# A change to a kernel

A Trainium2 kernel in Tile. Each change is traced through the code before it is run; then its result is given, and at the end why.

## The inputs

From the reference program:

~~~python
D_MODEL = 1024
BATCH = 1
SEQ = 512
DEPTH = 2
GRID_W = 64
CTX_LEN = 256
N_ADA = 9
EPS = 1e-6
NEG_INF = -1e30
ROPE_BASE = 10000.0
D_FF = ((8 * D_MODEL // 3 + 127) // 128) * 128
HEAD_DIM = 64
NA_HEADS = 4
NA_WIN_ROWS = 8
NA_WIN_COLS = 16
NA_QBLOCK_COLS = 16
NA_KBLOCK_COLS = 32
D_A = NA_HEADS * HEAD_DIM
GM_GROUPS = 4
GM_WIDTH = 64
GM_CHUNK = 128
D_B = GM_GROUPS * GM_WIDTH
DA_HEADS = 4
DA_QK_DIM = 64
DA_V_DIM = 2 * DA_QK_DIM
DA_QBLOCK = 128
D_C = DA_HEADS * DA_V_DIM
D_QK_C = DA_HEADS * 2 * DA_QK_DIM
D_MIX = D_A + D_B + D_C
SPLIT_SIZES = (D_A, D_A, D_A, D_B, D_B, D_QK_C, D_QK_C, D_C)
SPLIT_POINTS = (D_A, 2 * D_A, 3 * D_A, 3 * D_A + D_B, 3 * D_A + 2 * D_B,
                3 * D_A + 2 * D_B + D_QK_C, 3 * D_A + 2 * D_B + 2 * D_QK_C)
D_IN = 3 * D_A + 2 * D_B + 2 * D_QK_C + D_C
kernel_name = "hybrid_natten_gmlp_diffattn_dit_block"
_first_inputs = setup_inputs
_narrow_inputs = setup_inputs
~~~

The reference program's inputs, by name, type and shape:

~~~text
x: float32 [1, 512, 1024]
c: float32 [1, 1024]
ctx: float32 [1, 256, 1024]
c_ctx: float32 [1024]
w_ada: float32 [2, 1024, 9216]
b_ada: float32 [2, 9216]
ffn1_w1: float32 [2, 1024, 2816]
ffn1_w3: float32 [2, 1024, 2816]
ffn1_w2: float32 [2, 2816, 1024]
w_in: float32 [2, 1024, 2816]
w_out: float32 [2, 1024, 1024]
na_rpb: float32 [2, 4, 15, 31]
gm_ws: float32 [2, 4, 128, 128]
gm_bs: float32 [2, 4, 128]
gm_norm: float32 [2, 4, 64]
da_lq1: float32 [2, 64]
da_lk1: float32 [2, 64]
da_lq2: float32 [2, 64]
da_lk2: float32 [2, 64]
da_subln: float32 [2, 128]
ffn2_w1: float32 [2, 1024, 2816]
ffn2_w3: float32 [2, 1024, 2816]
ffn2_w2: float32 [2, 2816, 1024]
final_norm: float32 [1024]
~~~

## The kernel

This version passes the check below. Parts that the changes do not touch are left out, as marked.

~~~python
import math
from contextlib import ExitStack
import numpy as np
import concourse.bass as bass
import concourse.tile as tile
from concourse import mybir
from concourse._compat import with_exitstack
from concourse.masks import make_identity
F32 = mybir.dt.float32
F32R = mybir.dt.float32r
AF = mybir.ActivationFunctionType
ALU = mybir.AluOpType
AX = mybir.AxisListType
PSUM = bass.MemoryType.PSUM
DRAM = bass.MemoryType.DRAM
P = 128
D = 1024
NK = D // P
DFF = 2816
NF = DFF // P
LAT = 512
CTX = 256
TOK = LAT + CTX
DEPTH = 2
NH = 4
GRID = 64
EPS = 1e-6
NEG = -1e30
UB = 6
UW = UB * P
AW = 512
NADA = 9 * NK
LEAD = 2 * NK
OFF = {"qa": 0, "ka": 256, "va": 512, "ub": 768, "vb": 1024, "qd": 1280, "kd": 1792, "vd": 2304}
KC0 = [min(max(16 * j - 8, 0), GRID - 32) for j in range(4)]
CL = (0, LAT, 0)
CC = (LAT, CTX, 1)
CLA = (0, 256, 0)
CLB = (256, 256, 0)
GROUPS = [[0, 1]] + [list(range(a, a + 4)) for a in range(2, NF, 4)]
def ffn_steps():
    seq = [("up2", [0, 1])]
    nxt = 2
    for g in GROUPS:
        while nxt <= min(g[-1] + 1, NF - 1):
            seq.append(("up", [nxt]))
            nxt += 1
        seq.append(("down", g))
    return seq
def att_blocks(l):
    c0 = {n: o // P for n, o in OFF.items()}
    seq = []
    for k in range(NK):
        seq += [("win", l, 0, k, c0["va"]), ("win", l, 0, k, c0["va"] + 1)]
        seq += [("win", l, 0, k, c0["qa"]), ("win", l, 0, k, c0["ka"])]
    def nat(name, i):
        return [("win", l, 0, k, c0[name] + 2 * i + j) for k in range(NK) for j in range(2)]
    def col(name, i):
        return [("win", l, 0, k, c0[name] + i) for k in range(NK)]
    seq += nat("vb", 0) + col("ub", 0) + col("ub", 1) + col("qa", 1) + col("ka", 1)
    for h in range(NH):
        if h % 2 == 0:
            seq += nat("vd", h // 2)
        seq += col("kd", h) + col("qd", h)
    for part in (range(0, 4), range(4, NK)):
        for d in range(NK):
            seq += [("wout", l, 0, k, d) for k in part]
    return seq
def stream_order():
    order = []
    for l in range(DEPTH):
        for which in (1, 2):
            for kind, ffs in ffn_steps():
                if kind == "up2":
                    for k in range(NK):
                        for ff in ffs:
                            order += [("w1", l, which, k, ff), ("w3", l, which, k, ff)]
                elif kind == "up":
                    for w in ("w1", "w3"):
                        order += [(w, l, which, k, ffs[0]) for k in range(NK)]
                else:
                    for d in range(NK):
                        order += [("w2", l, which, ff, d) for ff in ffs]
# ... lines 84 to 86 left out
ORDER = stream_order()
POS = {b: i for i, b in enumerate(ORDER)}
NU = -(-len(ORDER) // UB)
class Weights:
    def __init__(self, nc, big, rawp, src):
        self.nc, self.big, self.rawp, self.src = nc, big, rawp, src
        self.raw, self.tiles = {}, {}
        self.dma_at = self.conv_at = self.cur = 0
        self.ahead_by = 4
    def _dma(self, u):
        while self.dma_at <= min(u, NU - 1):
            t = self.rawp.tile([P, UW], F32, name="wraw", tag="raw")
            self.nc.sync.dma_start(out=t, in_=self.src[self.dma_at])
            self.raw[self.dma_at] = t
            self.dma_at += 1
    def _conv(self, u):
        nc = self.nc
        while self.conv_at <= min(u, NU - 1):
            self._dma(self.conv_at + 2)
            raw = self.raw.pop(self.conv_at)
            t = self.big.tile([P, 2, UW], F32R, name="w", tag="T6")
            nc.scalar.activation(t[:, 0], raw, AF.Copy)
            nc.gpsimd.tensor_tensor(t[:, 1], raw, t[:, 0].bitcast(F32), ALU.subtract)
            self.tiles[self.conv_at] = t
            self.conv_at += 1
    def ahead(self, limit=None):
        if self.conv_at <= self.cur + (self.ahead_by if limit is None else limit):
            self._conv(self.conv_at)
    def get(self, key, n=1):
        i = POS[key]
        u, o = divmod(i, UB)
        self.cur = max(self.cur, u)
        self._conv(u)
        t = self.tiles[u]
        return t[:, 0, o * P : (o + n) * P], t[:, 1, o * P : (o + n) * P]
@with_exitstack
def trunk(ctx: ExitStack, tc, a, out):
    nc = tc.nc
    big = ctx.enter_context(tc.tile_pool(name="big", bufs=27))
    rawp = ctx.enter_context(tc.tile_pool(name="rawp", bufs=5))
    tmpp = ctx.enter_context(tc.tile_pool(name="tmpp", bufs=6))
    accp = ctx.enter_context(tc.tile_pool(name="accp", bufs=2))
    cst = ctx.enter_context(tc.tile_pool(name="cst", bufs=1))
    sml = ctx.enter_context(tc.tile_pool(name="sml", bufs=4))
    psA = ctx.enter_context(tc.tile_pool(name="psA", bufs=2, space=PSUM))
    psB = ctx.enter_context(tc.tile_pool(name="psB", bufs=4, space=PSUM))
    drp = ctx.enter_context(tc.tile_pool(name="drp", bufs=1, space=DRAM))
    ctx.enter_context(tc.manual_schedule())
    def t6(shape, dt, name):
        return big.tile(shape, dt, name=name, tag="T6")
    def tmp(n, name="tmp"):
        return tmpp.tile([P, n], F32, name=name, tag="tmp")
    def bank(shape=(P, 512), name="bk"):
        return psB.tile(list(shape), F32, name=name, tag="B")
    def banks(name="bks"):
        return psA.tile([P, 2, 512], F32, name=name, tag="A")
    def small(n, name):
        return sml.tile([P, n], F32, name=name, tag=name)
    def f(ap):
        return ap.bitcast(F32)
    def touch(func):
        nc.scalar.activation(spare, ones[:, 0:1], func)
    def split(hi, lo, src, scale=None):
        if scale is None:
            nc.scalar.activation(hi, src, AF.Copy)
            nc.vector.tensor_tensor(lo, src, f(hi), ALU.subtract)
        else:
            nc.scalar.activation(hi, src, AF.Copy, scale=scale)
            nc.vector.scalar_tensor_tensor(lo, src, scale, f(hi), ALU.mult, ALU.subtract)
    def mm3(o, s, m, first, last):
        nc.tensor.matmul(o, s[0], m[0], start=first, stop=False)
        nc.tensor.matmul(o, s[0], m[1], start=False, stop=False)
        nc.tensor.matmul(o, s[1], m[0], start=False, stop=last)
    def pair(t, cols, rows=slice(None)):
        return t[rows, 0, cols], t[rows, 1, cols]
    ident = cst.tile([P, P], F32, name="ident")
    make_identity(nc, ident)
    ones = cst.tile([P, P], F32, name="ones")
    nc.vector.memset(ones, 1.0)
    spare = cst.tile([P, 1], F32, name="spare")
    mhalf = cst.tile([P, 24], F32, name="mhalf")
    nc.vector.memset(mhalf, -0.5)
    cT = cst.tile([P, NK, 2], F32, name="cT")
    cpad = tmp(NK * 32, "cpad").rearrange("p (k w) -> p k w", w=32)
    nc.vector.memset(cpad, 0.0)
    sel = cst.tile([P, 2], F32, name="sel")
    nc.vector.tensor_reduce(sel, ident.rearrange("p (j w) -> p w j", w=32)[:, 0:2], AX.X, ALU.add)
    cB = cst.tile([P, 2, 2, AW], F32, name="cB")
    part = cst.tile([P, NK, 4], F32, name="part")
    bada = cst.tile([P, DEPTH, 72], F32, name="bada")
    modT = [cst.tile([P, 72, 2], F32, name=f"modT{l}") for l in range(DEPTH)]
    s1 = [cst.tile([P, 3, NK, 2], F32, name=f"s1_{l}") for l in range(DEPTH)]
    gt = [cst.tile([P, 3, NK, 2], F32, name=f"gt_{l}") for l in range(DEPTH)]
    fin = cst.tile([P, NK], F32, name="fin")
    subg = cst.tile([P, DEPTH], F32, name="subg")
    lam = cst.tile([P, DEPTH], F32, name="lam")
    nc.sync.dma_start(out=cT, in_=a["cT"])
    nc.sync.dma_start(out=bada, in_=a["badaT"])
    class Ada:
        def __init__(self):
            self.units = [(l, n) for l in range(DEPTH) for n in range(NADA)][LEAD:]
            self.at = self.dma_at = 0
            self.raw = {}
            self.done = {(0, m) for m in range(2)}
        def fetch(self, u):
            while self.dma_at <= min(u, len(self.units) - 1):
                l, n = self.units[self.dma_at]
                t = t6([P, 3, AW], F32, "araw")
                nc.sync.dma_start(out=t[:, 0:2], in_=a["wadaT"][l, n])
                self.raw[self.dma_at] = t
                self.dma_at += 1
        def unit(self):
            if self.at >= len(self.units):
                return
            l, n = self.units[self.at]
            self.fetch(self.at)
            raw = self.raw.pop(self.at)
            self.at += 1
            for v in range(2):
                for h in range(2):
                    nc.vector.tensor_tensor_reduce(
                        out=raw[:, 2],
                        in0=raw[:, h],
                        in1=cB[:, v, h],
                        op0=ALU.mult,
                        op1=ALU.add,
                        scale=1.0,
                        scalar=0.0,
                        accum_out=part[:, n % NK, 2 * v + h : 2 * v + h + 1],
                    )
            if n % NK == NK - 1:
                m = n // NK
                sums = small(2 * NK, "asum")
                halves = part.rearrange("p c (v h) -> p c v h", h=2)
                s2 = sums.rearrange("p (c v) -> p c v", v=2)
                nc.vector.tensor_tensor(s2, halves[:, :, :, 0], halves[:, :, :, 1], ALU.add)
                self.store(l, NK * m, NK, sums)
                self.done.add((l, m))
        def store(self, l, c0, n, src):
            nc.vector.tensor_tensor(
                modT[l][:, c0 : c0 + n, :],
                src.rearrange("p (c v) -> p c v", v=2),
                bada[:, l, c0 : c0 + n, None].to_broadcast([P, n, 2]),
                ALU.add,
            )
        def need(self, l, m):
            while (l, m) not in self.done:
                self.unit()
            self.derive(l, m, 0, NK)
        def derive(self, l, m, k0, n):
            src = modT[l][:, 8 * m + k0 : 8 * m + k0 + n, :]
            if m % 3 == 1:
                nc.vector.tensor_scalar(s1[l][:, m // 3, k0 : k0 + n], src, 1.0, None, ALU.add)
            elif m % 3 == 2:
                nc.vector.tensor_scalar(gt[l][:, m // 3, k0 : k0 + n], src, 1.0 if m == 5 else 0.5, None, ALU.mult)
    ada = Ada()
    W = Weights(nc, big, rawp, a["wst"])
    X = [None] * 4
    def xs(d, ch):
        return X[d // 2][:, d % 2, ch[0] : ch[0] + ch[1]]
    class Norm:
        def __init__(self, ch):
            self.ch = ch
            self.acc = accp.tile([P, ch[1]], F32, name="acc", tag="acc")
            self.n, self.sq = 0, None
        def add(self, src):
            n = self.ch[1]
            if self.n == 0:
                nc.scalar.activation(self.acc, src, AF.Square)
            else:
                sq = tmp(n, "sq")
                nc.scalar.activation(sq, src, AF.Square)
                self.push()
                self.sq = sq
            self.n += 1
        def push(self):
            if self.sq is not None:
                nc.vector.tensor_tensor(self.acc, self.acc, self.sq, ALU.add)
                self.sq = None
        def root(self, count):
            self.push()
            nt = self.ch[1] // P
            self.bc = ps = bank(name="bc")
            for t in range(nt):
                nc.tensor.matmul(ps[:, t : t + 1], self.acc[:, t * P : (t + 1) * P], ones[:, 0:1], start=True, stop=True)
            self.rs = rstd(ps[:, 0:nt], nt, count)
        def spread(self):
            spread(self.rs, self.ch[1] // P, self.bc)
    def rstd(src, n, count):
        ms = small(24, "ms")
        nc.vector.tensor_scalar(ms[:, 0:n], src, 1.0 / count, EPS, ALU.mult, ALU.add)
        rs = small(24, "rs")
        nc.gpsimd.tensor_tensor(rs[:, 0:n], ms[:, 0:n], mhalf[:, 0:n], ALU.pow)
        return rs
    def diag(rs, n, c0=0):
        dg = tmp(512, "dg")
        nc.vector.tensor_tensor(
            dg[:, 0 : n * P].rearrange("p (t q) -> p t q", q=P),
            ident[:, None, :].to_broadcast([P, n, P]),
            rs[:, c0 : c0 + n, None].to_broadcast([P, n, P]),
            ALU.mult,
        )
        return dg
    def spread(rs, n, ps):
        dg = diag(rs, n)
        nc.tensor.matmul(ps[:, 0 : n * P], ones, dg[:, 0 : n * P], start=True, stop=True)
        return ps
    def norm_gen(nm, xn, l, sub, run=NK):
        c0, n, v = nm.ch
        nm.root(D)
        yield
        nm.spread()
        yield
        sh = [modT[l][:, 24 * sub + k, v : v + 1] for k in range(NK)]
        last = None
        def low(k, val):
            hi, lo = pair(xn[k], slice(c0, c0 + n))
            nc.vector.scalar_tensor_tensor(lo, val, sh[k], f(hi), ALU.add, ALU.subtract)
        for k in range(NK):
            val = tmp(n, "val")
            nc.vector.scalar_tensor_tensor(val, xs(k, nm.ch), s1[l][:, sub, k, v : v + 1], nm.bc[:, 0:n], ALU.mult, ALU.mult)
            nc.scalar.activation(xn[k][:, 0, c0 : c0 + n], val, AF.Identity, bias=sh[k])
            if last is not None:
                low(*last)
                yield
            last = (k, val)
            if k % run == run - 1:
                low(*last)
                last = None
                yield
    def drain(g):
        for _ in g:
            pass
    class Prep:
        def __init__(self, chs, l=None, sub=None):
            self.chs, self.l, self.sub = chs, l, sub
            if l is not None:
                ada.need(l, 3 * sub)
                ada.need(l, 3 * sub + 1)
                self.xn = new_xn()
            self.gens = []
        def start(self, nm):
            nm.push()
            self.gens.append(norm_gen(nm, self.xn, self.l, self.sub))
        def tick(self, seg, step):
            for c, g in enumerate(self.gens):
                n = 0
                if len(self.chs) > 2:
                    n = step in (1, 6) if seg == c + 1 else seg == c + 2
                elif c == 0:
                    n = (0, 1, 0, 0, 1, 1, 1, 1)[step] if seg == 1 else 2
                elif seg == 2:
                    n = (0, 0, 0, 1, 0, 1, 4, 4)[step]
                for _ in range(n):
                    next(g, None)
        def finish(self, c):
            drain(self.gens[c])
    PACE, PACE0 = (0, 1, 1), (2, 1, 1)
    def up_tail(ps1, ps3, n, g, c0):
        s = tmp(n, "silu")
        nc.scalar.activation(s, ps1, AF.Silu)
        nc.vector.tensor_tensor(s, s, ps3, ALU.mult)
        hi, lo = pair(g, slice(c0, c0 + n))
        split(hi, lo, s)
    def up2_gen(l, which, ffs, ch, xn, G):
        c0, n, v = ch
        ps = [banks("up") for _ in ffs]
        touch(AF.Silu)
        for k in range(NK):
            for i, ff in enumerate(ffs):
                for w in range(2):
# ... lines 358 to 369 left out
    def up_gen(l, which, ff, ch, xn, G):
        c0, n, v = ch
        if n > 256:
            ps = banks("up")
        else:
            ps = bank((P, 2, 256), "upc")
        for w in range(2):
            for k in range(NK):
                mm3(
                    ps[:, w, 0:n],
                    W.get((("w1", "w3")[w], l, which, k, ff)),
                    pair(xn[k], slice(c0, c0 + n)),
                    k == 0,
                    k == NK - 1,
                )
                if k % 4 == 3:
                    W.ahead()
                    if w and k == NK - 1:
                        up_tail(ps[:, 0, 0:n], ps[:, 1, 0:n], n, G[ff], c0)
                    yield
    def gate_add(ps, l, sub, d, ch):
        x = xs(d, ch)
        nc.vector.scalar_tensor_tensor(x, ps, gt[l][:, sub, d, ch[2] : ch[2] + 1], x, ALU.mult, ALU.add)
    def down_gen(l, which, ffs, ch, G, nm):
        c0, n, v = ch
        sub = 0 if which == 1 else 2
        for d in range(NK):
            ps = bank(name="dn")
            for i, ff in enumerate(ffs):
                mm3(
                    ps[:, 0:n],
                    W.get(("w2", l, which, ff, d)),
                    pair(G[ff], slice(c0, c0 + n)),
                    i == 0,
                    i == len(ffs) - 1,
                )
            W.ahead()
            gate_add(ps[:, 0:n], l, sub, d, ch)
            if nm is not None:
                nm.add(xs(d, ch))
            yield
    def new_xn():
        return [t6([P, 2, TOK], F32R, "xn") for _ in range(NK)]
    def ffn(l, which, whole, prep, after, per, late=None):
        sub = 0 if which == 1 else 2
        G = {}
        W.ahead_by = 4
        xn, chs = prep.xn, prep.chs
        hooks = NF - 2 + len(GROUPS) - 1
        stop = min(ada.at + (4 if late else 0) + per[0] + (per[1] + per[2]) * hooks, len(ada.units))
        def more(n):
            for _ in range(n):
                if ada.at < stop:
                    ada.unit()
            ada.fetch(min(ada.at + 1, stop - 1))
        for kind, ffs in ffn_steps():
            if kind == "up2":
                for ff in ffs:
                    G[ff] = t6([P, 2, TOK], F32R, "g")
                for c, ch in enumerate(chs):
                    seg = len(chs) + c
                    if c == 0 or late is not None:
                        for step, _ in enumerate(up2_gen(l, which, ffs, ch, xn, G)):
                            if step < NK:
                                prep.tick(seg, step)
                            if c and step % 2:
                                more(1)
                        if c == 0 and late is not None:
                            G[2] = t6([P, 2, TOK], F32R, "g")
                            for step, _ in enumerate(up_gen(l, which, 2, ch, xn, G)):
                                prep.tick(0, step)
                    else:
                        prep.finish(c)
                        for i, ff in enumerate(ffs):
                            for step, _ in enumerate(up_gen(l, which, ff, ch, xn, G)):
                                prep.tick(seg, 4 * i + step)
                if late is not None:
                    late()
                more(per[0])
            elif kind == "up":
                begun = ffs[0] in G
                if not begun:
                    G[ffs[0]] = t6([P, 2, TOK], F32R, "g")
                for ch in whole[1:] if begun else whole:
                    drain(up_gen(l, which, ffs[0], ch, xn, G))
                    more(per[1 if ch is CL else 2])
            elif ffs[-1] < NF - 1:
                if ffs[0] == 0:
                    ada.need(l, 3 * sub + 2)
                for ch in whole:
                    drain(down_gen(l, which, ffs, ch, G, None))
                    more(per[1 if ch is CL else 2])
                for ff in ffs:
                    del G[ff]
            else:
                xn.clear()
                nxt = after()
                for c, ch in enumerate(nxt.chs):
                    nm = Norm(ch)
                    for step, _ in enumerate(down_gen(l, which, ffs, ch, G, nm)):
                        nxt.tick(c, step)
                    nxt.start(nm)
                return nxt
    class Filler:
        def __init__(self):
            self.queue, self.timed, self.done = [], [], set()
            self.cur = None
            self.credit, self.ratio = 0.0, 1.0
        def add(self, tag, gen):
            self.queue.append((tag, gen))
        def step(self):
            for t in list(self.timed):
                t[0] -= 1
# ... lines 483 to 485 left out
            if self.cur is None:
                if not self.queue:
                    return None
                self.cur = self.queue.pop(0)
            cost = next(self.cur[1], None)
            if cost is None:
                self.done.add(self.cur[0])
# ... lines 493 to 495 left out
        def until(self, tag):
            while tag not in self.done:
                self.step()
        def spend(self, cost):
            self.credit += cost * self.ratio
            while self.credit > 0:
                c = self.step()
                if c is None:
                    return
                self.credit -= c
        def later(self, n, fn):
            self.timed.append([n, fn])
        def finish(self):
            while self.step() is not None or self.timed:
                pass
    def attention(l, prep, after):
        xn = prep.xn
        both = l < DEPTH - 1
        W.ahead_by = 2
        lam_init = 0.8 - 0.6 * math.exp(-0.3 * l)
        xsave = drp.tile([4, P, 2, TOK], F32, name=f"xsave{l}")
        msave = drp.tile([4, P, 2, TOK], F32, name=f"msave{l}")
        vsave = drp.tile([LAT, 2, 256], F32, name=f"vsave{l}")
        qch = [CL, CC] if both else [CL]
        ncol = TOK if both else LAT
        F = Filler()
        def save(tile_, i):
            nc.sync.dma_start(out=msave[i, :, :, 0:ncol], in_=f(tile_[:, :, 0:ncol]))
        def cols(ch):
            return slice(ch[0], ch[0] + ch[1])
        def wkey(name, k, i=0):
            return ("win", l, 0, k, OFF[name] // P + i)
        def nat_mm(ps, tt, k, name, i):
            mm3(ps, pair(xn[k], slice(tt * P, (tt + 1) * P)), W.get(wkey(name, k, 2 * i), 2), k == 0, k == NK - 1)
        def col_mm(ps, ch, k, name, i):
            mm3(ps[:, 0 : ch[1]], W.get(wkey(name, k, i)), pair(xn[k], cols(ch)), k == 0, k == NK - 1)
        def nat_gen(name, i, tts, use):
            for tt in tts:
                ps = bank(name="nat")
                for k in range(NK):
                    nat_mm(ps[:, 0:256], tt, k, name, i)
                    if k == 4:
                        W.ahead()
                use(tt, ps[:, 0:256])
                yield 2620
        def col_gen(name, i, chs, use):
            for ch in chs:
                ps = bank(name="tp")
                for k in range(NK):
                    col_mm(ps, ch, k, name, i)
                    if k % 4 == 3:
                        W.ahead()
                        if ch is CL and k == 3:
                            yield 2590
                use(ch, ps[:, 0 : ch[1]])
                yield 2600
        stage = [t6([P, 2, 2, 256], F32R, "vst") for _ in range(2)]
        vac = t6([P, 2, 2, 256], F32R, "vac")
        qa, ka = {}, {}
        mixa, mixb, mixc = {}, {}, {}
        def va_use(tt, ps):
            dst = stage[tt // 2][:, tt % 2] if tt < 4 else vac[:, tt - 4]
            split(dst[:, 0], dst[:, 1], ps)
        def qk_use(t, scale):
            def use(ch, ps):
                c0, n, v = ch
                hi, lo = pair(t, cols(ch))
                if scale is not None and v == 0:
                    q = tmp(n, "qj")
                    r = n // GRID
                    nc.scalar.activation(
# ... lines 567 to 577 left out
        def qk_na(i):
            qa[i], ka[i] = t6([P, 2, TOK], F32R, "qa"), t6([P, 2, TOK], F32R, "ka")
            return qk_use(qa[i], 0.125), qk_use(ka[i], None)
        use_q, use_k = qk_na(0)
        for c, ch in enumerate(prep.chs):
# ... lines 583 to 623 left out
        class NaUnit:
            def __init__(self, th, j, ctxq):
                self.th, self.j, self.ctxq, self.o = th, j, ctxq, None
                self.cost = 1700 if ctxq else 3500
            def prefetch(self):
                if not self.ctxq:
                    self.bias = rawp.tile([P, 3, 256], F32, name="nbias", tag="raw")
                    nc.sync.dma_start(out=self.bias, in_=a["nab"][l, self.th, self.j])
# ... lines 632 to 674 left out
            def s0b(self):
                n = 256 if self.ctxq else 512
                rs = small(2, "nrs")
                nc.vector.reciprocal(rs, self.ss)
                for h in range(2):
                    nc.vector.tensor_scalar(self.p[h][:, 0:n], self.p[h][:, 0:n], rs[:, h : h + 1], None, ALU.mult)
            def s1(self):
                nk = 2 if self.ctxq else 4
                self.pt = [t6([P, 4, 256], F32R, "npt") for _ in range(2)]
                for k0 in range(0, nk, 2):
                    ps = bank((P, 2, 256), "nat")
                    for i in range(2):
                        for h in range(2):
                            nc.tensor.transpose(
                                ps[:, i, h * P : (h + 1) * P], self.p[h][:, (k0 + i) * P : (k0 + i + 1) * P], ident
                            )
                    split(self.pt[0][:, k0 : k0 + 2], self.pt[1][:, k0 : k0 + 2], ps)
                self.p = None
# ... lines 693 to 734 left out
        def vb_use(tt, ps):
            nc.scalar.activation(gv[:, tt], ps, AF.Gelu)
            sq = tmp(256, "gsq")
            nc.scalar.activation(sq, gv[:, tt], AF.Square)
            nc.vector.tensor_reduce(sums[:, 4 * tt : 4 * tt + 4], sq.rearrange("p (g w) -> p g w", w=64), AX.X, ALU.add)
        def ub_use(i):
            def use(ch, ps):
                nc.scalar.activation(gu[:, i, cols(ch)], ps, AF.Gelu)
            return use
        def qk1_gen():
            uq, uk = qk_na(1)
            yield from col_gen("qa", 1, qch, uq)
            yield from col_gen("ka", 1, [CL, CC], uk)
# ... lines 748 to 753 left out
        def load_windows():
            src = vsave.rearrange("(h r c) e d -> h r c (e d)", h=2, c=GRID)
            for j in range(4):
                for half in range(2):
                    i = 2 * j + half
                    for r in range(4):
                        nc.sync.dma_start(
                            out=f(vaw[i // 3][32 * r : 32 * r + 32, i % 3]).rearrange("p e d -> p (e d)"),
                            in_=src[half, r, KC0[j] : KC0[j] + 32],
                        )
        load_windows()
        rs = rstd(sums[:, 0 : 4 * nt], 4 * nt, 64)
# ... lines 766 to 806 left out
        def vd_gen(i):
            vd[i] = [t6([P, 3, 2, 256], F32R, "vd") for _ in range(2)]
            def use(tt, ps):
                dst = vd[i][tt // 3][:, tt % 3]
                split(dst[:, 0], dst[:, 1], ps)
            yield from nat_gen("vd", i, range(6), use)
# ... lines 813 to 826 left out
                def turn():
                    nc.gpsimd.tensor_tensor(sw, sw, rope[:, 1], ALU.mult)
                    nc.vector.tensor_tensor(r, r, rope[:, 0], ALU.mult)
                def add():
                    nc.vector.tensor_tensor(r, r, sw, ALU.add)
                    nc.scalar.activation(hi, r, AF.Copy)
                def low():
                    nc.vector.tensor_tensor(lo, r, f(hi), ALU.subtract)
                    store[h] = t
                    F.done.add(f"{name}{h}")
# ... lines 837 to 845 left out
        def shared_bank(name, of):
            box = {}
            def get(j):
                if of(j) not in box:
                    box[of(j)] = bank((P, 2, 256), name)
                return box[of(j)]
            return get
        units = []
# ... lines 854 to 862 left out
        first.o, units[0] = units[0].o, first
        pts, craw = {}, {}
        class DiffUnit:
            def __init__(self, h, qt, last):
                self.h, self.qt, self.last, self.ctxq = h, qt, last, qt >= 4
                self.n = 256 if self.ctxq else TOK
                self.cost = 1900 if self.ctxq else 3600
            def prefetch(self):
                pass
            def s0(self):
# ... lines 873 to 877 left out
                rows = [slice(0, 64), slice(64, 128)]
                self.e = t6([P, 2, TOK], F32, "e")
                self.ss = small(2, "dss")
                nmx = small(2, "dmx")
                parts = ((0, 0, 0), (0, 1, 1), (1, 0, 2))
                if self.ctxq:
                    ps = banks("sc")
                    for x, y, z in parts:
                        for c in range(2):
                            nc.tensor.matmul(
                                ps[:, c, 0:256], q[rows[c], x, qc], k[rows[c], y, LAT:TOK], start=z == 0, stop=z == 2
                            )
                    nc.vector.tensor_reduce(nmx, ps[:, :, 0:256], AX.X, ALU.max, negate=True)
                    for c in range(2):
                        nc.scalar.activation(
# ... lines 893 to 896 left out
                for x, y, z in parts:
                    for ks in (slice(0, LAT), slice(LAT, TOK)):
                        for c in range(2):
                            nc.tensor.matmul(pss[c][:, ks], q[rows[c], x, qc], k[rows[c], y, ks], start=z == 0, stop=z == 2)
                for c in range(2):
                    nc.vector.tensor_reduce(nmx[:, c : c + 1], pss[c][:, 0:TOK], AX.X, ALU.max, negate=True)
                    nc.scalar.activation(
                        self.e[:, c], pss[c][:, 0:TOK], AF.Exp, bias=nmx[:, c : c + 1], accum_out=self.ss[:, c : c + 1]
                    )
            def s0b(self):
                n = self.n
                rs = small(2, "drs")
                nc.vector.reciprocal(rs, self.ss)
                e0, e1 = self.e[:, 0, 0:n], self.e[:, 1, 0:n]
                nc.vector.tensor_scalar(e1, e1, rs[:, 1:2], lam[:, l : l + 1], ALU.mult, ALU.mult)
                nc.vector.scalar_tensor_tensor(e0, e0, rs[:, 0:1], e1, ALU.mult, ALU.subtract)
            def s1(self):
                key = (self.h, self.qt // 2)
                if key not in pts:
                    pts[key] = [t6([P, 6, 256], F32R, "pt") for _ in range(2)]
                hi, lo = pts[key]
                q0 = (self.qt % 2) * P
                nkt = self.n // P
                for k0 in range(0, nkt, 3):
                    m = min(3, nkt - k0)
                    ps = bank(name="dt")
                    for i in range(m):
                        nc.tensor.transpose(
                            ps[:, i * P : (i + 1) * P], self.e[:, 0, (k0 + i) * P : (k0 + i + 1) * P], ident
                        )
# ... lines 927 to 929 left out
            def s2(self):
# ... lines 931 to 936 left out
                for i, tt in enumerate(kts):
                    v = [vd[h // 2][tt // 3][:, tt % 3, e, (h % 2) * P : (h % 2) * P + P] for e in range(2)]
                    mm3(o[:, 0:256], v, (hi[:, i], lo[:, i]), i == 0, i == len(kts) - 1)
                c0 = (self.qt - 1) * P
                nc.scalar.activation(craw[h][:, c0 : c0 + 256], o[:, 0:256], AF.Copy)
                if self.last:
                    qd.pop(h)
                    kd.pop(h)
                    if h % 2:
                        vd.pop(h // 2)
                    tails.append(sub_norm(h))
        class Lazy(dict):
            def __missing__(self, i):
                self[i] = t6([P, 2, TOK], F32, "craw")
                return self[i]
        crt = Lazy()
        for h in range(NH):
            qts = ([4, 5] if both else []) + list(range(4))
            units += [DiffUnit(h, qt, qt == qts[-1]) for qt in qts]
        def sub_norm(h):
            src = craw.pop(h)
            m = t6([P, 2, TOK], F32R, "mixc")
            parts = [(0, 4)] + ([(4, 2)] if both else [])
            sqs = []
            for t0, n in parts:
                sqs.append(tmp(512, "ssq"))
                nc.scalar.activation(sqs[-1][:, 0 : n * P], src[:, t0 * P : (t0 + n) * P], AF.Square)
            yield
            st = bank(name="sst")
            for (t0, n), sq in zip(parts, sqs):
                for t in range(n):
                    nc.tensor.matmul(st[:, t0 + t : t0 + t + 1], sq[:, t * P : (t + 1) * P], ones[:, 0:1], start=True, stop=True)
            del sqs, sq
            nn = 6 if both else 4
            rs = rstd(st[:, 0:nn], nn, P)
            yield
            for t0, n in parts:
                dg = diag(rs, n, t0)
                yield
                bc = bank(name="sbc")
                nc.tensor.matmul(bc[:, 0 : n * P], ones, dg[:, 0 : n * P], start=True, stop=True)
                c = slice(t0 * P, (t0 + n) * P)
                val = tmp(512, "sval")
                nc.vector.scalar_tensor_tensor(
                    val[:, 0 : n * P], src[:, c], subg[:, l : l + 1], bc[:, 0 : n * P], ALU.mult, ALU.mult
                )
                nc.scalar.activation(m[:, 0, c], val[:, 0 : n * P], AF.Copy)
                yield
                nc.vector.tensor_tensor(m[:, 1, c], val[:, 0 : n * P], f(m[:, 0, c]), ALU.subtract)
                del val, dg
            if h % 2:
                del crt[h // 2]
            mixc[h] = m
        mixes = [None] * NK
        def reload_mixes():
            for i, k in ((0, 2), (1, 3), (2, 0), (3, 1)):
                mixes[k] = t6([P, 2, TOK], F32R, "mix")
                nc.sync.dma_start(out=f(mixes[k][:, :, 0:ncol]), in_=msave[i, :, :, 0:ncol])
            yield 0.0
        def reload_x():
            for k in range(NK):
                xn[k] = None
            for d2 in range(4):
                X[d2] = t6([P, 2, TOK], F32, "x")
                nc.sync.dma_start(out=X[d2], in_=xsave[d2])
            ada.need(l, 5)
            yield 5000.0
        def out_tile(d, ch, part):
            c0, n, v = ch
            ps = bank(name="op")
            for i, k in enumerate(part):
                mm3(ps[:, 0:n], W.get(("wout", l, 0, k, d)), pair(mixes[k], slice(c0, c0 + n)), i == 0, i == len(part) - 1)
            W.ahead()
            gate_add(ps[:, 0:n], l, 1, d, ch)
        def out_gen():
            for d in range(NK):
                for ch in qch:
                    out_tile(d, ch, range(0, 4))
                    yield 2600 if ch is CL else 1310
        F.queue.insert(len(F.queue) - 1, ("mixes", reload_mixes()))
        F.add("x", reload_x())
        F.add("outa", out_gen())
        tails = []
        N = len(units)
        fill = 104000.0 + (21000.0 if both else 0.0)
        F.ratio = 0.86 * fill / sum(u.cost for u in units)
        F.credit = 0.0
        for i in range(N + 2):
            if i + 1 < N:
                units[i + 1].prefetch()
            if i < N:
                units[i].s0()
            cost = units[min(i, N - 1)].cost
            F.spend(cost / 2)
            if 0 <= i - 2:
                units[i - 2].s2()
            F.spend(cost / 2)
            if i < N:
                units[i].s0b()
            if 0 <= i - 1 < N:
                units[i - 1].s1()
            for t in list(tails):
                if next(t, t) is t:
                    tails.remove(t)
        del vaw, vac
        while tails:
            F.step()
            for t in list(tails):
                if next(t, t) is t:
                    tails.remove(t)
        F.finish()
        del rope
        for h in range(NH):
            mixes[4 + h] = mixc[h]
        nxt = after()
        for c, ch in enumerate(nxt.chs):
            nm = Norm(ch)
            for d in range(NK):
                out_tile(d, ch, range(4, NK))
                nm.add(xs(d, ch))
                nxt.tick(c, d)
            nxt.start(nm)
        return nxt
    nc.scalar.activation(cT, cT, AF.Silu)
    nc.vector.tensor_copy(cpad[:, :, 0:2], cT)
    for d2 in range(4):
        X[d2] = t6([P, 2, TOK], F32, "x")
        nc.sync.dma_start(out=X[d2][:, :, 0:LAT], in_=a["xT"][:, 2 * d2 : 2 * d2 + 2, 0:LAT])
    first, rows, lv = {}, {}, []
    def fetch_first(c):
        first[c] = [t6([P, 2, AW], F32, "ada0") for _ in range(4)]
        for i, t in enumerate(first[c]):
            nc.sync.dma_start(out=t, in_=a["wada"][c, 2 * i : 2 * i + 2].rearrange("k p n -> p k n"))
    def first_ada(c):
        ps = bank(name="ada0ps")
        for k in range(NK):
            j = k % 4
            nc.tensor.matmul(
                ps[32 * j : 32 * j + 32],
                cpad[:, k, :],
                first[c][k // 2][:, k % 2],
                start=k < 4,
                stop=k >= 4,
                tile_position=(0, 32 * j),
            )
        del first[c]
        row = tmp(AW, "adarow")
        nc.scalar.activation(row, ps, AF.Copy)
        rows[c] = row
    def first_map(c):
        row = rows.pop(c)
        ps = bank(name="ada0t")
        for i in range(4):
            nc.tensor.matmul(ps[:, 2 * i : 2 * i + 2], row[:, i * P : (i + 1) * P], sel, start=True, stop=True)
        for m in range(2):
            ada.store(0, 8 * m + 2 * c, 2, ps[:, 4 * m : 4 * m + 4])
        ada.derive(0, 1, 2 * c, 2)
    for c in range(3):
        fetch_first(c)
        W._dma(c)
    nL, nC = Norm(CL), Norm(CC)
    for d in range(NK):
        nL.add(xs(d, CL))
    nL.push()
    xn = new_xn()
    gL, gC = norm_gen(nL, xn, 0, 0, 2), norm_gen(nC, xn, 0, 0)
    def begin():
        next(gL)
        next(gL)
        first_ada(0)
        W.ahead()
        fetch_first(3)
        W._dma(3)
        for d2 in range(4):
            nc.sync.dma_start(out=X[d2][:, :, LAT:TOK], in_=a["xT"][:, 2 * d2 : 2 * d2 + 2, LAT:TOK])
        W._dma(4)
        nc.sync.dma_start(out=cB, in_=a["cB"])
        for l in range(DEPTH):
            lv.append(tmp(256, "lv"))
            nc.sync.dma_start(out=lv[l], in_=a["lamv"][l])
        nc.sync.dma_start(out=fin, in_=a["finT"])
        nc.sync.dma_start(out=subg, in_=a["subg"])
        first_map(0)
        next(gL)
        next(gL)
        first_ada(1)
        yield
        for c in range(1, 4):
            first_map(c)
            next(gL)
            next(gL)
            yield
            if c < 3:
                first_ada(c + 1)
                yield
        for d in range(0, NK, 4):
            for e in range(d, d + 4):
                nC.add(xs(e, CC))
            yield
        nC.push()
        nc.scalar.activation(cB, cB, AF.Silu)
        yield
        yield from gC
    class First(Prep):
        def __init__(self):
            super().__init__([CL, CC])
            self.xn = xn
            self.g = begin()
            next(self.g)
        def tick(self, seg, step):
            for _ in range((1, 0, 1, 4)[step] if seg == 0 else 1):
                next(self.g, None)
        def finish(self, c):
            drain(self.g)
    def lambdas():
        for l in range(DEPTH):
            init = 0.8 - 0.6 * math.exp(-0.3 * l)
            dots = small(2, "dots")
            for i in range(2):
                pr = tmp(64, "lpr")
                nc.vector.tensor_tensor(
                    pr, lv[l][:, 128 * i : 128 * i + 64], lv[l][:, 128 * i + 64 : 128 * i + 128], ALU.mult
                )
                nc.vector.tensor_reduce(dots[:, i : i + 1], pr, AX.X, ALU.add)
            nc.scalar.activation(dots, dots, AF.Exp)
            nc.vector.scalar_tensor_tensor(lam[:, l : l + 1], dots[:, 0:1], init, dots[:, 1:2], ALU.add, ALU.subtract)
            nc.vector.tensor_scalar(subg[:, l : l + 1], subg[:, l : l + 1], 1.0 - init, None, ALU.mult)
        lv.clear()
    class Last(Prep):
        def start(self, nm):
            nm.push()
            self.gens.append(self.tail(nm))
        def tail(self, nm):
            c0, n, v = nm.ch
            nm.root(D)
            yield
            nm.spread()
            yield
            for d in range(NK):
                o = tmp(n, "o")
                nc.vector.scalar_tensor_tensor(o, xs(d, nm.ch), fin[:, d : d + 1], nm.bc[:, 0:n], ALU.mult, ALU.mult)
                nc.sync.dma_start(out=out[d * P : (d + 1) * P, c0 : c0 + n], in_=o)
                yield
    full, thirds, halves = [CL, CC], [CLA, CLB, CC], [CLA, CLB]
    prep = First()
    for l in range(DEPTH):
        last = l == DEPTH - 1
        prep = ffn(l, 1, full, prep, lambda: Prep(thirds, l, 1), *((PACE,) if l else (PACE0, lambdas)))
        prep = attention(l, prep, lambda: Prep(halves if last else thirds, l, 2))
        if last:
            prep = ffn(l, 2, [CL], prep, lambda: Last(halves), (0, 0, 0))
            for c in range(2):
                prep.finish(c)
        else:
            prep = ffn(l, 2, full, prep, lambda: Prep(thirds, l + 1, 0), PACE)
def _pack(i):
    f32 = np.float32
# ... lines 1194 to 1202 left out
    tokens = np.concatenate([i["x"][0], i["ctx"][0]], 0)
    xT = tokens.T.reshape(NK, P, TOK).transpose(1, 0, 2)
    cT = np.stack([i["c"][0], i["c_ctx"]], -1).reshape(NK, P, 2).transpose(1, 0, 2)
    lead = np.concatenate([np.r_[256 * c : 256 * c + 256, D + 256 * c : D + 256 * c + 256] for c in range(4)])
    wada = i["w_ada"][0][:, lead].reshape(NK, P, 4, AW).transpose(2, 0, 1, 3)
    wadaT = i["w_ada"].transpose(0, 2, 1).reshape(DEPTH, NADA, P, 2, AW)
    cB = np.broadcast_to(np.stack([i["c"][0], i["c_ctx"]]).reshape(1, 2, 2, AW), (P, 2, 2, AW))
    rows, kh = LAT // GRID, 8
    nab = np.zeros((DEPTH, 2, 4, P, 3, kh * 32), f32)
    r = np.arange(rows)
    dr = np.arange(kh)[None, :] - r[:, None] + 7
    for j in range(4):
# ... lines 1215 to 1220 left out
        b = np.where(inw[None, None, None, :, None, :], b, f32(NEG))
        nab[:, :, j, :, 0:2] = b.reshape(DEPTH, 2, 2, P, kh * 32).transpose(0, 1, 3, 2, 4)
    t = np.arange(LAT)
    fr = (f32(10000.0) ** (-np.arange(16, dtype=f32) / f32(16))).astype(f32)
    ang = np.concatenate([(t // GRID).astype(f32)[:, None] * fr, (t % GRID).astype(f32)[:, None] * fr], -1)
    cos, sin = np.cos(ang).T, np.sin(ang).T
    rope = np.stack([np.tile(cos, (4, 1)), np.concatenate([-sin, sin, -sin, sin], 0)], 1).astype(f32)
    gmn = np.broadcast_to(i["gm_norm"].reshape(DEPTH, 1, 256), (DEPTH, P, 256))
    wsT = i["gm_ws"].transpose(0, 3, 1, 2).reshape(DEPTH, P, 4 * P)
    bsb = np.repeat(i["gm_bs"].reshape(DEPTH, 2, 2, P), 64, axis=2).transpose(0, 2, 1, 3).reshape(DEPTH, P, 2 * P)
    lamv = np.concatenate([i["da_lq1"], i["da_lk1"], i["da_lq2"], i["da_lk2"]], -1)
    lamv = np.broadcast_to(lamv[:, None, :], (DEPTH, P, 256))
    return {
        "wst": wst.reshape(NU, P, UW),
# ... lines 1235 to 1238 left out
        "cB": cB,
        "badaT": i["b_ada"].reshape(DEPTH, 72, P).transpose(2, 0, 1),
        "nab": nab,
        "rope": rope,
# ... lines 1243 to 1249 left out
def kernel(**inputs):
# ... lines 1251 to 1254 left out
    aps = {
        k: nc.dram_tensor(f"in_{k}_dram", v.shape, mybir.dt.from_np(v.dtype), kind="ExternalInput").ap()
        for k, v in arrays.items()
    }
    out = nc.dram_tensor("out_dram", (D, LAT), F32, kind="ExternalOutput").ap()
    with tile.TileContext(nc) as tc:
        trunk(tc, aps, out)
    r = _run(nc, [{f"in_{k}_dram": v for k, v in arrays.items()}], core_ids=[0])
# ... lines 1263 to 1265 left out
~~~

## The check

Each version is built for the chip and then run in the instruction-level simulator with its race detector on. The run must end, and the outputs must be finite and agree with the reference within bounds. A version can fail by a data race, a semaphore race, a deadlock, NaN or inf, wrong values, a read of memory that it has not written, or a refusal by the build. The simulator fills memory that was never written with NaN and refuses most reads of bytes that still belong to an earlier tile. Tile gives a tile its slot at its first write; tiles of one tag take their slots in the order in which the code first writes them, while other ready work may be reordered; a deadlock over slots is found when the kernel is built. The race detector takes semaphore waits and drains, with what follows from them, as order. Queue order serves between TensorE's matmuls and transposes, except in the row-tile case below; on another engine it does not order a compute instruction's write after an earlier compute instruction's read, whatever the distance. It also counts as data races, when nothing orders them, two engines on one PSUM bank and 32-partition quadrant, reads included; two matmuls from different row tiles of one tiling mode into one bank and quadrant; and two Pool instructions in which different Q7 cores both read or both write the same 16 partitions, the cores being counted from each operand's start partition. A wait on an engine's compute instruction covers its earlier compute instructions. Most reads of SBUF or PSUM bytes last written under another tensor's name are refused, padding included.

## Change 1, to the kernel above

~~~diff
--- before.py
+++ after.py
@@ -270,8 +270,12 @@
             for t in range(nt):
                 nc.tensor.matmul(ps[:, t : t + 1], self.acc[:, t * P : (t + 1) * P], ones[:, 0:1], start=True, stop=True)
             self.rs = rstd(ps[:, 0:nt], nt, count)
+        def diag(self):
+            self.dg = diag(self.rs, self.ch[1] // P)
         def spread(self):
-            spread(self.rs, self.ch[1] // P, self.bc)
+            n = self.ch[1]
+            nc.tensor.matmul(self.bc[:, 0:n], ones, self.dg[:, 0:n], start=True, stop=True)
+            self.dg = None
     def rstd(src, n, count):
         ms = small(24, "ms")
         nc.vector.tensor_scalar(ms[:, 0:n], src, 1.0 / count, EPS, ALU.mult, ALU.add)
@@ -287,13 +291,11 @@
             ALU.mult,
         )
         return dg
-    def spread(rs, n, ps):
-        dg = diag(rs, n)
-        nc.tensor.matmul(ps[:, 0 : n * P], ones, dg[:, 0 : n * P], start=True, stop=True)
-        return ps
     def norm_gen(nm, xn, l, sub, run=NK):
         c0, n, v = nm.ch
         nm.root(D)
+        yield
+        nm.diag()
         yield
         nm.spread()
         yield
@@ -332,11 +334,11 @@
             for c, g in enumerate(self.gens):
                 n = 0
                 if len(self.chs) > 2:
-                    n = step in (1, 6) if seg == c + 1 else seg == c + 2
+                    n = step in (1, 4, 6) if seg == c + 1 else seg == c + 2
                 elif c == 0:
-                    n = (0, 1, 0, 0, 1, 1, 1, 1)[step] if seg == 1 else 2
+                    n = (0, 1, 0, 1, 1, 1, 1, 1)[step] if seg == 1 else 2
                 elif seg == 2:
-                    n = (0, 0, 0, 1, 0, 1, 4, 4)[step]
+                    n = (0, 0, 0, 1, 1, 1, 4, 4)[step]
                 for _ in range(n):
                     next(g, None)
         def finish(self, c):
@@ -416,7 +418,7 @@
         W.ahead_by = 4
         xn, chs = prep.xn, prep.chs
         hooks = NF - 2 + len(GROUPS) - 1
-        stop = min(ada.at + (4 if late else 0) + per[0] + (per[1] + per[2]) * hooks, len(ada.units))
+        stop = min(ada.at + (6 if late else 0) + per[0] + (per[1] + per[2]) * hooks, len(ada.units))
         def more(n):
             for _ in range(n):
                 if ada.at < stop:
@@ -435,9 +437,12 @@
                             if c and step % 2:
                                 more(1)
                         if c == 0 and late is not None:
+                            W.ahead_by = 0
                             G[2] = t6([P, 2, TOK], F32R, "g")
                             for step, _ in enumerate(up_gen(l, which, 2, ch, xn, G)):
                                 prep.tick(0, step)
+                                if step % 2 == 0:
+                                    more(1)
                     else:
                         prep.finish(c)
                         for i, ff in enumerate(ffs):
@@ -445,6 +450,7 @@
                                 prep.tick(seg, 4 * i + step)
                 if late is not None:
                     late()
+                    W.ahead_by = 4
                 more(per[0])
             elif kind == "up":
                 begun = ffs[0] in G
@@ -1103,6 +1109,7 @@
     def begin():
         next(gL)
         next(gL)
+        next(gL)
         first_ada(0)
         W.ahead()
         fetch_first(3)
@@ -1111,8 +1118,9 @@
             nc.sync.dma_start(out=X[d2][:, :, LAT:TOK], in_=a["xT"][:, 2 * d2 : 2 * d2 + 2, LAT:TOK])
         W._dma(4)
         nc.sync.dma_start(out=cB, in_=a["cB"])
+        both_lv = rawp.tile([P, DEPTH, 256], F32, name="lv", tag="raw")
         for l in range(DEPTH):
-            lv.append(tmp(256, "lv"))
+            lv.append(both_lv[:, l])
             nc.sync.dma_start(out=lv[l], in_=a["lamv"][l])
         nc.sync.dma_start(out=fin, in_=a["finT"])
         nc.sync.dma_start(out=subg, in_=a["subg"])
@@ -1144,7 +1152,7 @@
             self.g = begin()
             next(self.g)
         def tick(self, seg, step):
-            for _ in range((1, 0, 1, 4)[step] if seg == 0 else 1):
+            for _ in range((1, 1, 1, 4)[step] if seg == 0 else 1):
                 next(self.g, None)
         def finish(self, c):
             drain(self.g)
@@ -1169,6 +1177,8 @@
         def tail(self, nm):
             c0, n, v = nm.ch
             nm.root(D)
+            yield
+            nm.diag()
             yield
             nm.spread()
             yield
~~~

### Trace

**Step 1. Hunks in order.**
- `Norm.diag` / `Norm.spread`: the diagonal tile (tag "tmp", 6 slots) is now built by one method, kept in `self.dg`, and consumed by the ones-matmul into `self.bc` in another.
- The nested `spread` is removed; `norm_gen` gains a yield between root and spread.
- `Prep.tick`: each schedule gains one advance.
- `stop`: 4 becomes 6 for the `late` call.
- `ffn`: `W.ahead_by = 0` from before `up_gen(2)` to after `late()`; two extra `more(1)` calls at steps 0 and 2. Tag "T6", 27 slots.
- `begin`: a third `next(gL)`; `lv` becomes two slices of one `rawp` tile, tag "raw", 5 slots.
- `First.tick`: (1,0,1,4) becomes (1,1,1,4). `Last.tail`: one more phase.

**Step 2. Names and operands.** Does `diag(...)` inside method `diag` call itself? A class body is not an enclosing scope for its methods, so the name resolves to trunk's nested `diag(rs, n, c0=0)`. It returns a [P,512] tile of which `0:n*P` is written. The matmul reads `self.dg[:, 0:n]` with n = `ch[1]`, exactly the bytes written (512 or 256). The printed callers of the old nested `spread` are only `Norm.spread`; `sub_norm` uses `diag` and its own matmul. Lines 766 to 806 and others are left out, so a hidden caller cannot be excluded or assumed.

**Step 3. `begin` and gL (run 2).** Yields of gL are now root, diag, spread, then two per pair of k. Three `next` calls run root, diag and spread. After `first_map(0)` two calls write k=0,1: the first does val0, val1, low(0), the second low(1). The loop c = 1..3 gives six more calls, 3 pairs. Total 3 + 8 = 11, all k covered, and each pair follows its `first_map`, which writes modT and s1. Closed by the count.

**Step 4. Ticks of `First` in up2 for CL.** The constructor stops after `first_ada(1)`. Ticks 0 to 7: pair 1, ada2, pair 2, ada3, pair 3, adds 0-3, adds 4-7, then push and `nc.scalar.activation(cB, cB, AF.Silu)`. Part of `up2_gen` is left out; `if step < NK` allows eight ticks. Then `up_gen(2)` yields four times: ticks 1,1,1,4 run gC's root, diag, spread, and four k-yields (low 0..3, hi 0..4). up2 for CC reads xn[0] first; after each step one more low is written: step 0 gives low(4), step 3 gives low(7). The read of xn[k] always follows its write. The fifth tick exhausts the generator.

**Step 5. Do the early ada units see the raw cB?** `more(1)` at step 0 runs `unit()`, which reads `cB[:, v, h]`. The Silu was issued at tick 7 of the preceding segment, so it precedes these reads in code, and Tile's tracking of the tile's write makes VectorE wait for ScalarE. Values are right. Counting pace: 2 + 4 (odd steps 1,3,5,7 of CC) = 6, matching `6 if late`. `store` and `part` remain serial on VectorE, in the same unit order.

**Step 6. Big slots, tag T6, worst point.** up2 uses positions 0..31 (units 0..5) and CC reads them again, so they stay live. With `cur` = 5 and ahead 4, conversion could reach unit 9, but `W.ahead()` converts one unit a call, with one call in `begin` and eight in `up2` for CL: nine weight tiles. X 4, xn 8, G[0] and G[1] 2, weights 9: 23. G[2] has no slot until its first write at the end of `up_gen`.
At step 0 `unit` fetches araw 0, then `fetch(at+1)` with at = 1 fetches 1 and 2: 26. At step 2 araw 1 is consumed and araw 3 fetched; araw 0's VectorE readers come earlier. At step 3 G[2] is first written: araw 0 and 1 are finished, live 23 + araw 2, 3 = 25, and G[2] makes 26.
Could weights push past this? In `up_gen` cur is at most 7 and `conv_at <= cur + 0` is false at conv_at = 9. In CC the same holds. At CC step 1 araw 2 is consumed and unit 0 (positions 0..5) has ended, before araw 4. It fits, and every wait points to an earlier instruction. After `late()` ahead returns to 4; units 0..4 are finished then: X4, xn8, G3, units 5..11 = 7, araw up to 3, total 25.

**Step 7. The raw slot of `both_lv`.** Size 2·256·4 = 2048 bytes against a 3072-byte slot. Raw 0..4 fill all five slots; `both_lv` comes sixth and takes the slot of raw 0. Who frees it? `W.ahead()` in `begin` has already issued conversion 0 (ScalarE copy, Pool subtract). The sync queue waits there, but what conversion 0 needs, such as `first_ada(0)`, cpad, the phases of gL before it and earlier DMAs, does not lie behind the lv DMA. Next, raw 5 is fetched by `_conv(3)`, after conversions 1 and 2. At a late trip, conversion 8 has raw 8, 9, 10 and lv: four of five. Must lv be freed out of turn? It is read in `lambdas`, while raws released earlier leave free slots, and slots come from a free pool. No deadlock.
Both halves are written by the two DMAs, each `lv[l]` is [P,256], and `lambdas` reads columns 0..255 of it. Every byte is written under this tile's name.

**Step 8. Tick counts of `Prep`.** Generators have 3 + 8 = 11 yields. Thirds: steps 1, 4, 6 of seg c+1 give 3, seg c+2 gives 8: 11, so gens[0] is complete before the consumer's seg 3. Halves c=0: seg 1 sums to 6 (root, diag, spread, low 0..2), then two per step; up2 step 0 needs low(0), step 1 needs low(1): written. Halves c=1: 1,1,1,4,4 = 11. `finish` drains the rest. The attention consumer is partly left out. `Last.tail` follows the same 11 phases and is finished explicitly.

**Step 9. The longer life of dg.** Six "tmp" slots. In a down segment of thirds: dg 1 (steps 4 to 6), the older generator's val 2 at peak, sq 1 pending: 4; with a new sq instead of the second val, also 4. A silu adds one in the up segments, where no sq is pending. In `First`, during CL's `up_gen(2)`, dg, one or two vals and silu: at most 4. Moving lv out frees two more.
`bc` is taken and finished at the same ticks as before, so "B" banks are held no longer. root's columns are read by `rstd` on VectorE, diag reads rs, and the matmul over `bc` reads dg, so that read precedes the overwrite by data dependence. The tag "rs" now ends at diag, no later than before.

**Step 10. Weighing.** No step produced a fault. The riskiest new access is araw being fetched during `up_gen(2)` with 26 of the 27 T6 slots used; `W.ahead_by = 0` and `conv_at <= cur` close it. Residual risk lies in left-out lines: a hidden `spread` call, or tight slot counts in attention. The forecast is a pass.

Verdict before the run: it passes the check (chance of passing: 86 in 100).

### Result

The version deadlocked.

~~~text
DeadlockException: Deadlock detected!
Tile w_8257 (needed by I-8258, InstActivation from kernel.py::108) is waiting for a slot of tag 'T6' of pool 'big' (bufs=27); all of that tag's slots are held by araw_4570, craw_7100, e_8190, kd_7771, kd_8039, mix_8215, mix_8217, mix_8219, mix_8221, mixc_7642, pt_8177, pt_8178, qd_7948, rope_6148, vd_7373, vd_7374, w_7998, w_8055, w_8240, xn_4631, xn_4632, xn_4633, xn_4634, xn_4635, xn_4636, xn_4637, xn_4638.
If the tiles on a line above must be live at the same time, raise bufs= for their tag or give some of them another tag.
  line 1270, in kernel: with tile.TileContext(nc) as tc:
~~~

## Trying a fix

All 27 T6 slots are taken when `w_8257` needs one. Besides attention's tiles the list names `araw_4570`, an ada tile left from the first `ffn`. Likely four odd steps in the partly hidden `up2_gen` give 4 units; the two new `more(1)` calls give 2, `per[0]` 2, the CC part of `up` 2 one: 9. So `ada.need(0, 2)`, which wants 8, runs none; before the change it ran one after 7. The 48 later hooks reach 57. `stop` is 6 + 2 + 2 * 25 = 58, although `whole[1:]` drops one hook. The last `more` therefore fetches unit 57, which nothing consumes before the next `ffn`. The old sums met at 56. The bound must equal the units run, so 6 becomes 5; calls without `late` drop no hook.

~~~diff
--- before.py
+++ after.py
@@ -419,5 +419,5 @@
         xn, chs = prep.xn, prep.chs
         hooks = NF - 2 + len(GROUPS) - 1
-        stop = min(ada.at + (6 if late else 0) + per[0] + (per[1] + per[2]) * hooks, len(ada.units))
+        stop = min(ada.at + (5 if late else 0) + per[0] + (per[1] + per[2]) * hooks, len(ada.units))
         def more(n):
             for _ in range(n):
~~~

With `stop` at 57 the last hook consumes unit 56 and fetches nothing, so attention starts with no `araw` tile and has all 27 slots, as before the change. The early units and their pace stay. The next `ffn` runs 57 to 107, and the one after reaches 128, so no tile is left there either. The remaining risk is a second fault behind the deadlock, such as the longer life of `dg` in hidden lines; a pass is likely. Chance of passing: 88 in 100.

The patched version passed the check.

The run confirms that one unit less in the bound removes the deadlock; it was not run on a chip and does not test the hand count separately. The four odd steps rest on left-out lines of `up2_gen`. The try errs on which call fetches unit 57: it is the `more` before the last, after which `ada.at` is 56 and `fetch(min(57, 57))` runs; the last one finds that unit already fetched. Its "all 27 slots" are not all free: the eight xn tiles that attention reads already hold some of them. The patch cures the fault; it keeps the six early units and gives up only the prefetch of unit 57 across attention.

## Why change 1 failed

Before attention, `stop` has to keep `ada.fetch` to units that the same `ffn` still consumes: a tile left over keeps its slot through attention, which had none to spare. Before the change, `ada.need(l, 3 * sub + 2)` protected the bound: it forced the one unit that the skipped CL hook did not run. With more early units that call finds its work done, and the bound overshoots.

On a chip. The build stops while the instructions are being ordered, so no program exists and nothing reaches a chip.

The trace in hindsight. Step 5 stopped short: its sum, "matching `6 if late`", compared only the part that the edit touched and never ran the pace to the end of `ffn`, where the forced unit of `need` no longer makes up for the skipped hook.

Step 6 headed its sum "worst point", but counted slots only around `up2` and `up_gen(2)` and did not ask whether an araw outlives `ffn`. Attention, which shares T6, got no check for a carried-over tile; step 10 mentioned "tight slot counts in attention" only as residual risk. The exact attention peak is partly in lines left out, but the extra live tile could be counted, given the four odd steps that step 5 assumed.

To carry over. When a change moves or adds paced consumers under a prefetch bound such as `stop`, count consumed units to the end of the loop, forced ones such as `need` included, against that bound. A prefetched tile left over holds its slot in whatever phase next shares the tag.
